# A change to a kernel

A Trainium2 kernel in raw Bass for eight cores. Each change is traced through the code before it is run; then its result is given, and at the end why.

## The inputs

From the reference program:

~~~python
D_MODEL = 1024
BATCH = 16
SEQ = 4096
DEPTH = 2
ATTN_WIDTH = D_MODEL // 2
ATTN_HEAD_DIM = 64
N_ATTN_HEADS = ATTN_WIDTH // ATTN_HEAD_DIM
Q_BLOCK = 128
SSM_WIDTH = D_MODEL // 4
SSM_GROUP_CH = 16
SSM_GROUPS = SSM_WIDTH // SSM_GROUP_CH
SSM_STATE = 64
POOL_WIDTH = D_MODEL // 4
POOL_WINDOWS = (2, 4, 8, 16)
POOL_GROUPS = len(POOL_WINDOWS)
POOL_CH = POOL_WIDTH // POOL_GROUPS
N_BRANCHES = 3
D_FF = 4 * D_MODEL
NORM_EPS = 1e-6
IN_SPLITS = (ATTN_WIDTH, ATTN_WIDTH, ATTN_WIDTH, N_ATTN_HEADS, SSM_WIDTH, POOL_WIDTH, N_BRANCHES * D_MODEL)
IN_COLS = sum(IN_SPLITS)
IN_OFFSETS = tuple(int(o) for o in np.cumsum(IN_SPLITS)[:-1])
def setup_inputs(seed: int = 0) -> dict:
    key = jax.random.key(seed)
    ks = jax.random.split(key, 32)
    f32 = jnp.float32
    L = DEPTH
    nrm = lambda k, shape, scale: jax.random.normal(k, shape, f32) * scale
    a_im_base = math.pi * jnp.arange(SSM_STATE, dtype=f32)
    return {
        'x': nrm(ks[0], (BATCH, SEQ, D_MODEL), 1.0),
        'mix_norm': 1.0 + nrm(ks[1], (L, D_MODEL), 0.02),
        'w_in': nrm(ks[2], (L, D_MODEL, IN_COLS), D_MODEL ** -0.5),
        'b_forget': jax.random.uniform(ks[3], (L, N_ATTN_HEADS), f32, 1.0, 5.0),
        'q_norm': 1.0 + nrm(ks[4], (L, ATTN_HEAD_DIM), 0.02),
        'k_norm': 1.0 + nrm(ks[5], (L, ATTN_HEAD_DIM), 0.02),
        'ssm_a_re': -0.5 + nrm(ks[6], (L, SSM_GROUPS, SSM_STATE), 0.01),
        'ssm_a_im': a_im_base + nrm(ks[7], (L, SSM_GROUPS, SSM_STATE), 0.01),
        'ssm_log_dt': jax.random.uniform(ks[8], (L, SSM_GROUPS), f32, math.log(1e-3), math.log(1e-1)),
        'ssm_b_re': nrm(ks[9], (L, SSM_GROUPS, SSM_STATE, SSM_GROUP_CH), (2 * SSM_GROUP_CH) ** -0.5),
        'ssm_b_im': nrm(ks[10], (L, SSM_GROUPS, SSM_STATE, SSM_GROUP_CH), (2 * SSM_GROUP_CH) ** -0.5),
        'ssm_c_re': nrm(ks[11], (L, SSM_GROUPS, SSM_GROUP_CH, SSM_STATE), SSM_STATE ** -0.5),
        'ssm_c_im': nrm(ks[12], (L, SSM_GROUPS, SSM_GROUP_CH, SSM_STATE), SSM_STATE ** -0.5),
        'ssm_d': nrm(ks[13], (L, SSM_WIDTH), 1.0),
        'w_glu': nrm(ks[14], (L, SSM_WIDTH, 2 * SSM_WIDTH), SSM_WIDTH ** -0.5),
        'pool_w': nrm(ks[15], (L, POOL_GROUPS, POOL_CH, POOL_CH), POOL_CH ** -0.5),
        'pool_scale': 1.0 + nrm(ks[16], (L, POOL_WIDTH), 0.02),
        'w_br_attn': nrm(ks[17], (L, ATTN_WIDTH, D_MODEL), ATTN_WIDTH ** -0.5),
        'w_br_ssm': nrm(ks[18], (L, SSM_WIDTH, D_MODEL), SSM_WIDTH ** -0.5),
        'w_br_pool': nrm(ks[19], (L, POOL_WIDTH, D_MODEL), POOL_WIDTH ** -0.5),
        'b_gate': nrm(ks[20], (L, N_BRANCHES * D_MODEL), 0.01),
        'w_out': nrm(ks[21], (L, D_MODEL, D_MODEL), D_MODEL ** -0.5),
        'mlp_norm': 1.0 + nrm(ks[22], (L, D_MODEL), 0.02),
        'w_up': nrm(ks[23], (L, D_MODEL, D_FF), D_MODEL ** -0.5),
        'w_down': nrm(ks[24], (L, D_FF, D_MODEL), D_FF ** -0.5),
    }
~~~

## The kernel

This version passes the check below. Parts that the changes do not touch are left out, as marked.

~~~python
import contextlib
import math
import numpy as np
import concourse.bass as bass
import concourse.mybir as mybir
from concourse.bass_utils import run_bass_kernel_spmd
F32 = mybir.dt.float32
BF16 = mybir.dt.bfloat16
ALU = mybir.AluOpType
AF = mybir.ActivationFunctionType
AX = mybir.AxisListType
D = 1024
DEPTH = 2
DFF = 4096
# ... lines 15 to 31 left out
        self.eng, self.idx, self.fn, self.deps, self.dma = eng, idx, fn, deps, dma
# ... lines 33 to 57 left out
    def op(self, eng, fn, reads=(), writes=(), dma=False):
        reads = [self._b(x) for x in reads]
        writes = [self._b(x) for x in writes]
        deps = {}
        for b in reads:
            if b.w is not None:
                deps[id(b.w)] = b.w
        for b in writes:
            if b.w is not None:
                deps[id(b.w)] = b.w
            for o in b.r.values():
                deps[id(o)] = o
        o = Op(eng, len(self.q[eng]), fn, list(deps.values()), dma)
        if dma:
            i = self.ndma[eng]
            self.ndma[eng] += 1
            o.sem = (eng, i % N_DMA_SEMS)
            o.semval = 16 * (i // N_DMA_SEMS + 1)
        self.q[eng].append(o)
        for b in reads:
            key = ("dma", eng, o.idx) if dma else eng
            b.r[key] = o
        for b in writes:
            b.w = o
            b.r = {}
        for d in o.deps:
            if not d.dma:
                d.needs_inc = True
        return o
    def dma(self, eng, out, in_, reads=(), writes=(), **kw):
        return self.op(eng, lambda e: e.dma_start(out=out, in_=in_, **kw), reads, writes, dma=True)
# ... lines 89 to 152 left out
class View:
# ... lines 154 to 159 left out
        self.seen = set()
# ... lines 161 to 163 left out
    def zone(self, off, end):
        pos = [int(off * 1024)]
        lim = int(end * 1024)
        def sb(name, shape, dtype, names=None):
            n = 1
            for d in shape[1:]:
                n *= d
            nb = n * (2 if dtype == BF16 else 4)
            nb = (nb + 31) // 32 * 32
            a = pos[0]
            pos[0] = a + nb
            assert pos[0] <= lim, (self.pfx, name, pos[0], lim)
            iv = (a, a + nb)
            self.ivs.append(iv)
            if names is None:
                self.gen.append(iv)
            else:
                for x in names:
                    self.special[x] = iv
            ap = self.c.arena[0:shape[0], a // 4:(a + nb) // 4]
            if dtype != F32:
                ap = ap.bitcast(dtype)
            ap = ap[:, 0:n]
            if len(shape) > 2:
                ks = ["a%d" % i for i in range(len(shape) - 1)]
                ap = ap.rearrange("p (" + " ".join(ks) + ") -> p " + " ".join(ks),
                                  **{k: d for k, d in zip(ks, shape[1:])})
            return ap
        return sb
    def resolve(self, names):
        out = []
        for n in names:
# ... lines 196 to 199 left out
            else:
                if n not in self.seen:
                    self.seen.add(n)
                    if n in self.special:
                        sn = self.c.snapshot([self.special[n]], self)
                    else:
                        if self.snap is None:
                            self.snap = self.c.snapshot(self.gen, self)
                        sn = self.snap
# ... lines 209 to 213 left out
    def op(self, eng, fn, reads=(), writes=(), dma=False):
        o = self.base.op(eng, fn, self.resolve(reads), self.resolve(writes), dma)
        self.last[("d",) + o.sem if dma else eng] = o
        return o
    def dma(self, eng, out, in_, reads=(), writes=(), **kw):
        return self.op(eng, lambda e: e.dma_start(out=out, in_=in_, **kw), reads, writes, dma=True)
# ... lines 220 to 226 left out
    def ps(self, bank, nb=1):
# ... lines 228 to 237 left out
def make_identity(s, ident, name="ident"):
    s.op("pool", lambda e: e.memset(ident[:], 1.0), writes=[name])
    s.op("pool", lambda e: e.affine_select(out=ident[:], in_=ident[:], pattern=[[-1, 128]],
                                           compare_op=ALU.is_equal, fill=0.0, base=0, channel_multiplier=1),
         reads=[name], writes=[name])
# ... lines 243 to 247 left out
def phase_a(c, l, NSEQ, S, x_d, P, scr, xname):
    s = View(c, f"a{l}.", {"pA0": [0], "pA1": [1], "pA2": [2], "pA3": [3], "pN0": [4], "pN1": [5], "pP": [6],
                           "pC": [7]})
    TT = 512
    NTS = S // TT
    NT = NSEQ * NTS
# ... lines 254 to 262 left out
    gcol = z("gcol", [128, 8], F32, ["gcol"])
# ... lines 264 to 266 left out
    ident = z("ident", [128, 128], BF16, ["ident"])
    identf = z("identf", [128, 128], F32, ["identf"])
# ... lines 269 to 279 left out
    hT = [h0, z("hT1", [128, 8, TT], BF16)]
# ... lines 281 to 296 left out
    mul, add, sub = ALU.mult, ALU.add, ALU.subtract
    def load(i):
        if i < NT:
            s.dma("sp", X[i % 2][:], x_d[:, i * TT:(i + 1) * TT].rearrange("(k p) t -> p k t", p=128),
                  reads=xname(i), writes=[f"X{i % 2}"])
    load(0)
    s.dma("act", gcol[:], P["mix_norm"][l].rearrange("(kc p) -> p kc", p=128), writes=["gcol"],
          allow_slow_non_contiguous=True)
# ... lines 305 to 317 left out
    for i, nm in ((0, "q_norm"), (1, "k_norm")):
# ... lines 319 to 328 left out
    def consts():
# ... lines 330 to 337 left out
    def make_mt():
        for g, w in enumerate(POOL_WINDOWS):
# ... lines 340 to 347 left out
            TT_(s, "pool", MT[:, g * 3 + 0, :], mtmp[:], identf[:], sub, ["mtmp", "identf"], ["MT"])
            TS(s, "dve", mrat[:], iot[:], 1.0, add, ["iot"], ["mrat"])
            s.op("dve", lambda e: e.reciprocal(out=mrat[:], in_=mrat[:]), reads=["mrat"], writes=["mrat"])
            TS(s, "dve", mrat[:], mrat[:], float(w), mul, ["mrat"], ["mrat"], scalar2=1.0, op1=ALU.max)
            TT_(s, "dve", mrat[:], mrat[:], mtmp[:], mul, ["mrat", "mtmp"], ["mrat"])
            TT_(s, "dve", MT[:, g * 3 + 2, :], mrat[:], identf[:], sub, ["mrat", "identf"], ["MT"])
# ... lines 354 to 357 left out
                 reads=["mtmp"], writes=["mtmp"])
            CP(s, "pool", MT[:, g * 3 + 1, :], mtmp[:], ["mtmp"], ["MT"])
    ctr = {"a": 0, "n": 0, "v": 0, "q": 0}
    def front(i):
        if i >= NT:
# ... lines 363 to 376 stand in the diff
        if i == 0:
            PN, pn = pA[0], "pA0"
        else:
            PN, pn = pN[ctr["n"] % 2], f"pN{ctr['n'] % 2}"
            ctr["n"] += 1
        MM(s, PN[:], onesf[:], A0[:], ["onesf", "acc0"], [pn])
        ACTF(s, lnx[:], PN[:], AF.Ln, [pn], ["lnx"], scale=1.0 / D, bias=EPS)
        ACTF(s, R[:], lnx[:], AF.Exp, ["lnx"], ["R"], scale=-0.5)
        yield
        H, hn = hT[i % 2], f"hT{i % 2}"
        for kc in range(8):
            s.op("dve", lambda e, kc=kc: e.scalar_tensor_tensor(
                out=H[:, kc, :], in0=Xt[:, kc, :], scalar=gcol[:, kc:kc + 1], in1=R[:], op0=mul, op1=mul),
                reads=[xn, "gcol", "R"], writes=[hn])
            yield
        s.dma("sp", scr["hT"][:, i * TT:(i + 1) * TT].rearrange("(k p) t -> p k t", p=128), H[:], reads=[hn],
              writes=[f"@hT{i}"])
        load(i + 2)
        yield
    def back(i):
        if i < 0 or i >= NT:
            return
        q_, tq = divmod(i, NTS)
# ... lines 400 to 420 left out
        for kc in range(2):
            for g in (2 * kc, 2 * kc + 1):
                po = 64 * (g % 2)
# ... lines 424 to 454 left out
        (i, isk, n, PA, pan, SQ, sn) = item
# ... lines 456 to 470 left out
    def do_slot(i, kind, n):
# ... lines 472 to 487 left out
        elif kind == "u":
# ... lines 489 to 492 left out
            CP(s, "act" if n == 0 else "dve", U[:, n],
# ... lines 494 to 498 left out
        elif kind == "f":
            for kc in range(8):
                MM(s, PA[:, 0:264], H[:, kc, 128 * n:128 * n + 128], win[:, kc, 1536:1800], ["winv", "winp", hn], [pan],
                   start=(kc == 0), stop=(kc == 7))
            TT_(s, "dve", fl[b][:, n, :], PA[:, 0:8], bfg[:], add, [pan, "bfg"], [f"fl{b}"])
            CP(s, "dve", ub[b][:, n, :], PA[:, 8:264], [pan], [f"ub{b}"])
        else:
            for kc in range(8):
                MM(s, PA[:], H[:, kc, 128 * n:128 * n + 128], win[:, kc, 1024:1536], ["winv", hn], [pan],
                   start=(kc == 0), stop=(kc == 7))
            CP(s, "act", vst[0][:, :, n, :], PA[:].rearrange("p (h c) -> p h c", h=8), [pan], ["vst"])
            if n == 3:
                s.dma("sp", scr["v"][q_, :, :, tq * 4:tq * 4 + 4, :].rearrange("h p j c -> p h (j c)"),
                      vst[0][:].rearrange("p h j c -> p h (j c)"), reads=["vst"], writes=[f"@v{q_}_{tq}"])
    def step(gens):
        for g in list(gens):
            try:
# ... lines 516 to 524 stand in the diff
        gens = [back(i - 1), front(i + 1)]
        if i < NT:
            for sl in slots(i):
                do_slot(*sl)
                if len(pend) > 1 or (pend and sl[1] == "u"):
                    norm(pend.pop(0))
# ... lines 531 to 533 left out
def make_scratch(nc, NSEQ, S):
    T = NSEQ * S
    QT = SSM_QT
    shapes = {
        "qT": ([NSEQ, 8, 64, S], BF16), "kT": ([NSEQ, 8, 64, S], BF16), "c3": ([NSEQ, 8, 3, S], BF16),
        "v": ([NSEQ, 8, 128, S // 128, 64], BF16), "hT": ([D, T], BF16), "h2T": ([D, T], BF16),
        "su": ([NSEQ, 16, 8, 16, S // QT, QT // 8], F32), "gy": ([NSEQ, 16, 8, 16, S // 8], BF16),
# ... lines 541 to 547 stand in the diff
PARAM_SHAPES = {
    "mix_norm": [DEPTH, D], "w_in": [DEPTH, D, INC], "b_forget": [DEPTH, NH], "q_norm": [DEPTH, DH],
    "k_norm": [DEPTH, DH], "ssm_a_re": [DEPTH, 16, 64], "ssm_a_im": [DEPTH, 16, 64], "ssm_log_dt": [DEPTH, 16],
    "ssm_b_re": [DEPTH, 16, 64, 16], "ssm_b_im": [DEPTH, 16, 64, 16], "ssm_c_re": [DEPTH, 16, 16, 64],
    "ssm_c_im": [DEPTH, 16, 16, 64], "ssm_d": [DEPTH, 256], "w_glu": [DEPTH, 256, 512],
    "pool_w": [DEPTH, 4, 64, 64], "pool_scale": [DEPTH, 256], "w_br_attn": [DEPTH, 512, D],
    "w_br_ssm": [DEPTH, 256, D], "w_br_pool": [DEPTH, 256, D], "b_gate": [DEPTH, 3 * D],
    "w_out": [DEPTH, D, D], "mlp_norm": [DEPTH, D], "w_up": [DEPTH, D, DFF], "w_down": [DEPTH, DFF, D],
# ... lines 556 to 558 left out
def TT_(s, eng, out, in0, in1, op, reads, writes):
    return s.op(eng, lambda e: e.tensor_tensor(out=out, in0=in0, in1=in1, op=op), reads, writes)
def TS(s, eng, out, in0, scalar1, op0, reads, writes, scalar2=None, op1=None):
    if op1 is None:
        return s.op(eng, lambda e: e.tensor_scalar(out=out, in0=in0, scalar1=scalar1, scalar2=None, op0=op0),
                    reads, writes)
    return s.op(eng, lambda e: e.tensor_scalar(out=out, in0=in0, scalar1=scalar1, scalar2=scalar2, op0=op0, op1=op1),
                reads, writes)
def ACTF(s, out, in_, func, reads, writes, scale=1.0, bias=None):
    if bias is None:
        return s.op("act", lambda e: e.activation(out=out, in_=in_, func=func, scale=scale), reads, writes)
    return s.op("act", lambda e: e.activation(out=out, in_=in_, func=func, scale=scale, bias=bias), reads, writes)
def CP(s, eng, out, in_, reads, writes):
    if eng == "act":
        return s.op("act", lambda e: e.copy(out=out, in_=in_), reads, writes)
    return s.op(eng, lambda e: e.tensor_copy(out=out, in_=in_), reads, writes)
def MM(s, out, lhsT, rhs, reads, writes, start=True, stop=True):
    return s.op("pe", lambda e: e.matmul(out, lhsT=lhsT, rhs=rhs, start=start, stop=stop), reads, writes)
def TR(s, out, in_, ident, reads, writes):
    return s.op("pe", lambda e: e.transpose(out=out, in_=in_, identity=ident), reads, writes)
# ... lines 579 to 592 left out
def run_gens(gens):
    gens = list(gens)
    while gens:
        for g in list(gens):
            try:
                next(g)
            except StopIteration:
                gens.remove(g)
def ssm_background(c, l, NSEQ, S, P, scr):
    s = View(c, f"g{l}.", {"bg0": [6], "bg1": [7]})
    bgp = [c.ps(6), c.ps(7)]
    sb = s.zone(66, 194)
    NTS = S // SSM_QT
    QT = SSM_QT
    JQ = QT // 64
    NQ = S // QT
    NS = S // 64
    NC8 = S // 8
    mul, add, sub = ALU.mult, ALU.add, ALU.subtract
    identf = sb("identf", [128, 128], F32)
    ident = sb("identb", [128, 128], BF16)
    acol = sb("acol", [128, 3, 8], F32)
# ... lines 615 to 620 stand in the diff
    RWr = sb("RWr", [128, 8, 65], F32)
    RWi = sb("RWi", [128, 8, 65], F32)
    tA = [[sb(f"tA{i}{j}", [128, 512], F32) for j in range(2)] for i in range(2)]
    bst = sb("bst", [128, 2, 8, 16], F32)
    bb = sb("bb", [128, 2, 8, 16], F32)
# ... lines 626 to 629 left out
    C0 = [sb(f"C0{i}", [128, 2, 128], BF16) for i in range(2)]
# ... lines 631 to 647 left out
    YS = [sb(f"YS{i}", [128, 2, QT], BF16) for i in range(2)]
    bk = [0]
    def bank():
        i = bk[0] % 2
        bk[0] += 1
# ... lines 653 to 659 stand in the diff
              P["ssm_log_dt"][l:l + 1, :].rearrange("o (k gl) -> o k gl", gl=2)[:, :, gl].partition_broadcast(64),
              writes=[f"acol2{gl}"], allow_slow_non_contiguous=True)
    for i in range(2):
# ... lines 663 to 679 stand in the diff
        TS(s, "dve", wglu[:, kc, 256:512], tA[0][kc][:, 256:512], 0.5, mul, [f"tA0{kc}"], ["wglu"])
    def setup():
        are, aim, dt = acol[:, 0, :], acol[:, 1, :], acol[:, 2, :]
        ardt, w, sn, cs, mag, t1, t2, den, cfr, cfi, nr = (sm[:, i, :] for i in range(11))
        ACTF(s, dt, dt, AF.Exp, ["acol20", "acol21"], ["acol"])
        TT_(s, "dve", ardt, are, dt, mul, ["acol", "acol0"], ["ardt"])
        TT_(s, "dve", w, aim, dt, mul, ["acol", "acol1"], ["w"])
        yield
        ACTF(s, mag, ardt, AF.Exp, ["ardt"], ["mag"])
        sincos(s, "dve", w, sn, cs, t1, t2, ["w"], "0")
# ... lines 690 to 692 left out
        TT_(s, "dve", abi, sn, mag, mul, ["sin0", "mag"], ["PW"])
        TS(s, "dve", nr, abr, -1.0, add, ["PW"], ["nr"])
        TT_(s, "dve", t1, are, are, mul, ["acol0", "sc10", "cos0"], ["ta"])
        TT_(s, "dve", t2, aim, aim, mul, ["acol1", "sc20", "cos0"], ["tb"])
        TT_(s, "dve", den, t1, t2, add, ["ta", "tb"], ["den"])
        s.op("dve", lambda e: e.reciprocal(out=den, in_=den), reads=["den"], writes=["den"])
        yield
        TT_(s, "dve", cfr, nr, are, mul, ["nr", "acol0", "acol1"], ["cfr"])
        TT_(s, "dve", t1, abi, aim, mul, ["PW", "acol0", "acol1"], ["ta"])
# ... lines 702 to 717 left out
        PB, pbn = bank()
        for part in range(2):
# ... lines 720 to 725 left out
        for part in range(2):
# ... lines 727 to 795 left out
        def mats(k):
            z = k % 2
            for part in range(2):
                PB, pbn = bank()
# ... lines 800 to 809 left out
            for gl in range(2):
                rr = slice(64 * gl, 64 * gl + 64)
                for half in range(2):
                    PB, pbn = bank()
                    if half == 0:
# ... lines 815 to 819 left out
                        for part in range(2):
                            MM(s, PB[:, 128:512], BP[z][rr, part, 56:64, :].rearrange("p e c -> p (e c)"),
                               wCA[z][rr, part, 0:24, :].rearrange("p e c -> p (e c)"), [f"BP{z}", f"wCA{z}"], [pbn],
                               start=False, stop=(part == 1))
                    else:
                        for part in range(2):
                            MM(s, PB[:], BP[z][rr, part, 56:64, :].rearrange("p e c -> p (e c)"),
                               wCA[z][rr, part, 24:56, :].rearrange("p e c -> p (e c)"), [f"BP{z}", f"wCA{z}"], [pbn],
                               start=(part == 0), stop=(part == 1))
                    yield
                    CP(s, "dve", wM[z][:, gl, 4 * half:4 * half + 4, :], PB[:].rearrange("p (d m) -> p d m", d=4),
                       [pbn], [f"wM{z}"])
# ... lines 832 to 834 left out
        yield from products(0)
        for k in range(8):
            gens = [mats(k)]
            if k + 1 < 8:
                gens.append(products(k + 1))
            while gens:
                for g in list(gens):
                    try:
                        next(g)
# ... lines 844 to 849 stand in the diff
                  scr["su"][q, 2 * gp:2 * gp + 2].rearrange("g t c Q x -> (t c) g (Q x)"),
                  reads=[f"@su{q}_{tq}_{2 * gp + g}" for tq in range(NTS) for g in range(2)], writes=[f"U_{gp}"])
        uv = U[:].rearrange("p g (Q m j) -> p g Q m j", Q=NQ, m=8)
        def loadbt(gp):
            s.dma("sp", wBT[gp % 2][:].rearrange("p a m n -> p (a m n)"), scr["wbt"][gp], reads=[f"@dbt{gp}"],
# ... lines 855 to 857 left out
        for _ in range(10):
            yield
        for gp in range(8):
            BTk, btn = wBT[gp % 2], f"wBT{gp % 2}"
            for gl in range(2):
                g = 2 * gp + gl
                for part in range(2):
                    for m in range(8):
                        MM(s, bgp[part][64 * gl:64 * gl + 64, gp * NS:(gp + 1) * NS],
                           BTk[:, part, m, 64 * gl:64 * gl + 64], uv[:, g, :, m, :], [f"U_{gp}", btn],
                           [f"bg{part}"], start=(m == 0), stop=(m == 7))
# ... lines 869 to 898 left out
    def outputs(q):
# ... lines 900 to 914 left out
        for _ in range(3):
# ... lines 916 to 934 left out
        def mms(g):
            z = (g // 2) % 2
            k, gl = divmod(g, 2)
# ... lines 938 to 968 left out
    def glu(q):
        T = U[:].rearrange("p (kc t) x -> p kc t x", kc=2)
# ... lines 971 to 973 left out
        for kc in range(2):
# ... lines 975 to 980 left out
        for _ in range(8):
            yield
        for Q in range(NQ):
            O, on = YS[Q % 2], f"YS{Q % 2}"
            for kc2 in range(2):
                B, bn = bank()
                A, an = bank()
                for (dstp, dn, off) in ((B, bn, 256), (A, an, 0)):
                    for kc in range(2):
                        MM(s, dstp[:, 0:QT], wglu[:, kc, off + 128 * kc2:off + 128 * kc2 + 128],
                           T[:, kc, :, Q * 64:(Q + 1) * 64], ["wglu"] + tn, [dn], start=(kc == 0), stop=(kc == 1))
                ACTF(s, sg[kc2][:], B[:, 0:QT], AF.Tanh, [bn], [f"sg{kc2}"], scale=0.5)
                yield
                s.op("dve", lambda e, kc2=kc2, A=A: e.scalar_tensor_tensor(
                    out=W_[kc2][:], in0=sg[kc2][:], scalar=1.0, in1=A[:, 0:QT], op0=add, op1=mul),
                    reads=[f"sg{kc2}", an], writes=[f"W_{kc2}"])
                CP(s, "pool", O[:, kc2, :].rearrange("p (j m t) -> p t m j", m=8, t=8),
                   W_[kc2][:].rearrange("p (t m j) -> p t m j", t=8, m=8), [f"W_{kc2}"], [on])
                yield
            s.dma("sp", scr["yssmT"][q, :, Q * QT:(Q + 1) * QT].rearrange("(kc p) t -> p kc t", p=128), O[:],
                  reads=[on], writes=[f"@ys{q}_{Q}"])
            yield
# ... lines 1003 to 1008 stand in the diff
        yield from glu(q)
SSM_QT = 512
def phase_b(c, l, NSEQ, S, P, scr, precast):
    s = View(c, f"b{l}.", {"pS0": [0, 1], "pS1": [2, 3], "pO0": [4], "pO1": [5]})
    NJ = S // 128
    NI = NJ // 4
    NTS = S // 512
    sb = s.zone(0, 66)
    ident = sb("ident", [128, 128], BF16)
    msk = sb("msk", [128, 256], BF16)
    vh = [sb(f"vh{i}", [128, NJ, 128], BF16) for i in range(2)]
    qT = [sb(f"qT{i}", [128, S], BF16) for i in range(2)]
    kT = [sb(f"kT{i}", [128, S], BF16) for i in range(2)]
# ... lines 1022 to 1024 left out
    oc_ = [sb(f"oc{i}", [128, 512], F32) for i in range(2)]
# ... lines 1026 to 1030 left out
    def load(g):
        if g >= len(heads):
            return
        q_, h = heads[g]
        b = g % 2
        s.dma("sp", kT[b][0:64, :], scr["kT"][q_, h], reads=[f"@k{q_}_{t}_{h // 2}" for t in range(NTS)],
              writes=[f"kT{b}"])
        s.dma("sp", qT[b][0:64, :], scr["qT"][q_, h], reads=[f"@q{q_}_{t}_{h // 2}" for t in range(NTS)],
              writes=[f"qT{b}"])
        s.dma("sp", qT[b][96:99, :], scr["c3"][q_, h], reads=[f"@c{q_}_{t}" for t in range(NTS)], writes=[f"qc{b}"])
# ... lines 1041 to 1051 stand in the diff
                                           fill=0.0, base=-128, channel_multiplier=-1), reads=["msk"], writes=["msk"])
    TS(s, "dve", msk[:], msk[:], -1.0, ALU.add, ["msk"], ["msk"], scalar2=1.0e30, op1=ALU.mult)
    LOOK = 2
    pairs = []
    for g, (q_, h) in enumerate(heads):
        for i4 in range(NI):
            for jp in range(2 * i4 + 2):
                pairs.append((g, q_, h, i4, jp))
    def stage1(t):
# ... lines 1061 to 1065 left out
        for u in range(2):
            j = 2 * jp + u
            jj = j - 4 * i4
            MM(s, PS[:, u * 512 + c0:u * 512 + 512], kT[b][:, j * 128:(j + 1) * 128],
               qT[b][:, i4 * 512 + c0:(i4 + 1) * 512], [f"qT{b}", f"kT{b}", f"qc{b}", f"kc{b}"], [psn], start=True,
               stop=(jj < 0))
            if jj >= 0:
                MM(s, PS[:, u * 512 + c0:u * 512 + jj * 128 + 128], ident[:], msk[:, 128 - 128 * u:256],
                   ["ident", "msk"], [psn], start=False, stop=True)
        ACTF(s, PT[:, :, c0:512], PS[:].rearrange("p (u x) -> p u x", u=2)[:, :, c0:512], AF.Exp, [psn], [ptn])
    def stage2(t):
# ... lines 1077 to 1081 left out
        for u in range(2):
            j = 2 * jp + u
            cb = 128 * max(0, j - 4 * i4)
            MM(s, PO[:, cb:512], vh[b][:, j, :], PT[:, u, cb:512], [ptn, f"vh{b}"], [pon],
               start=(j == 0), stop=(j == 4 * i4 + 3))
        if jp == 2 * i4 + 1:
            Y, yn = yb[gi % 2], f"yb{gi % 2}"
            OC, ocn = oc_[gi % 2], f"oc{gi % 2}"
            CP(s, "dve", OC[:], PO[:], [pon], [ocn])
            s.op("dve", lambda e: e.reciprocal(out=rc[:], in_=OC[64:128, :]), reads=[ocn], writes=["rc"])
            TT_(s, "dve", Y[:], OC[0:64, :], rc[:], ALU.mult, [ocn, "rc"], [yn])
            s.dma("pool", scr["yattnT"][q_, h * 64:(h + 1) * 64, i4 * 512:(i4 + 1) * 512], Y[:], reads=[yn],
# ... lines 1094 to 1102 stand in the diff
    done = 0
    alive = True
    pre = list(precast)
# ... lines 1106 to 1159 stand in the diff
    pbr = [c.ps(2), c.ps(3), c.ps(4)]
    po = [c.ps(5), c.ps(6)]
    pss = c.ps(7)
    mul, add, sub = ALU.mult, ALU.add, ALU.subtract
    def load(i):
        if i >= NT:
            return
        q_, tq = divmod(i, NTS)
        b = i % 2
        ts = slice(tq * TT, (tq + 1) * TT)
        s.dma("sp", hT[b][:], scr["hT"][:, i * TT:(i + 1) * TT].rearrange("(k p) t -> p k t", p=128),
              reads=[f"@hT{i}"], writes=[f"hT{b}"])
        s.dma("sp", yT[b][:, 0:4, :], scr["yattnT"][q_, :, ts].rearrange("(k p) t -> p k t", p=128),
              reads=[f"@ya{q_}_{h}_{tq}" for h in range(8)], writes=[f"ya{b}"])
        s.dma("sp", yT[b][:, 4:6, :], scr["yssmT"][q_, :, ts].rearrange("(k p) t -> p k t", p=128),
              reads=[f"@ys{q_}_{tq}"], writes=[f"ys{b}"])
        s.dma("sp", yT[b][:, 6:8, :], scr["ypoolT"][q_, :, ts].rearrange("(k p) t -> p k t", p=128),
              reads=[f"@yp{q_}_{tq}"], writes=[f"yp{b}"])
    def loadx(i):
        if i < NT:
            s.dma("sp", X[i % 2][:], x_d[:, i * TT:(i + 1) * TT].rearrange("(k p) t -> p k t", p=128),
                  reads=xname(i), writes=[f"X{i % 2}_{oc}" for oc in range(8)])
    wsrc = scr["wg"].rearrange("(k p) n -> p k n", p=128)
    wgd = [f"@wg{k}" for k in range(8)]
    def loadwg(m2):
        for b in range(3):
            o = b * D + 256 * m2
            s.dma("sp", wgs[m2][:, :, b, :], wsrc[:, :, o:o + 256], reads=wgd, writes=[f"wg{b}_{m2}"])
# ... lines 1188 to 1206 stand in the diff
    for hf in range(2):
        s.dma("sp", wout[:, :, 512 * hf:512 * hf + 512],
# ... lines 1209 to 1226 stand in the diff
        H, hn = hT[b2], f"hT{b2}"
        cs = slice(mc * 128, mc * 128 + 128)
        z = (i * 8 + mc) % 2
        Y = yT[b2]
        for b in range(3):
            PG, pgn = pg[ng[0] % 2], f"pg{ng[0] % 2}"
            ng[0] += 1
            for kc in range(8):
                MM(s, PG[:], wgs[mc // 2][:, kc, b, 128 * (mc % 2):128 * (mc % 2) + 128], H[:, kc, :], [f"wg{b}_{mc // 2}", hn], [pgn], start=(kc == 0),
                   stop=(kc == 7))
            G, gn = gt[b][z], f"gt{b}{z}"
            s.op("act", lambda e, G=G, PG=PG, b=b: e.activation(out=G[:], in_=PG[:], func=AF.Sigmoid, scale=1.0,
                                                                bias=bgc[:, b * 8 + mc:b * 8 + mc + 1]),
                 reads=[pgn, "bgc"], writes=[gn])
            wt, wn, k0, nk, yn = ((wba, "wba", 0, 4, f"ya{b2}"), (wbs, "wbs", 4, 2, f"ys{b2}"),
                                  (wbp, "wbp", 6, 2, f"yp{b2}"))[b]
            for kc in range(nk):
                MM(s, pbr[b][:], wt[:, kc, cs], Y[:, k0 + kc, :], [wn, yn], [f"pbr{b}"], start=(kc == 0),
# ... lines 1245 to 1247 left out
        TT_(s, "pool", g0[:], g0[:], g1[:], add, [f"gt0{z}", f"gt1{z}"], [f"gt0{z}"])
        TT_(s, "pool", mrg[b2][:, mc, :], g0[:], g2[:], add, [f"gt0{z}", f"gt2{z}"], [f"mrg{b2}"])
    def outp(i, oc):
# ... lines 1251 to 1253 left out
        for kc in range(8):
# ... lines 1255 to 1257 left out
        SQ, sn = sqx[oc % 2], f"sqx{oc % 2}"
# ... lines 1259 to 1275 left out
        for kc in kcs:
# ... lines 1277 to 1298 left out
def phase_mlp(c, l, T, x_d, scr, xout_d, hook):
    s = View(c, f"m{l}.", {"pu0": [0], "pu1": [1], "pu2": [2], "pu3": [3], "pd0": [4], "pd1": [5], "pd2": [6],
                           "pd3": [7]})
    TT = 512
    NT = T // TT
    z = s.zone(0, 66)
    hT = [z("hT0", [128, 8, TT], BF16, ["hT0"]), z("hT1", [128, 8, TT], BF16)]
    actT = z("actT", [128, 32, TT], BF16)
# ... lines 1307 to 1309 left out
    z = s.zone(70, 134)
    wup = [z(f"wup{g}", [128, 8, 512], BF16, [f"wup{g}"]) for g in range(8)]
    z = s.zone(134, 198)
    wdn = z("wdn", [128, 32, D], BF16)
    pu = [c.ps(i) for i in range(4)]
    pd = [c.ps(4 + i) for i in range(4)]
    def load(i):
        if i < NT:
            s.dma("sp", hT[i % 2][:], scr["h2T"][:, i * TT:(i + 1) * TT].rearrange("(k p) t -> p k t", p=128),
                  reads=[f"@h2_{i}"], writes=[f"hT{i % 2}"])
    def loadup(g):
        s.dma("sp", wup[g][:], scr["wup"].rearrange("(k p) n -> p k n", p=128)[:, :, 512 * g:512 * g + 512],
              reads=[f"@wup{k}" for k in range(8)], writes=[f"wup{g}"])
    load(0)
    for g in range(4):
        loadup(g)
    yield "pre"
# ... lines 1327 to 1336 stand in the diff
        for fc in range(32):
            Pb, pb = pu[fc % 4], f"pu{fc % 4}"
            for kc in range(8):
                MM(s, Pb[:], wup[fc // 4][:, kc, 128 * (fc % 4):128 * (fc % 4) + 128], H[:, kc, :],
                   [f"wup{fc // 4}", hn], [pb], start=(kc == 0), stop=(kc == 7))
            A, an = actT[:, fc, :], f"actT{fc}"
            R, rn = rl[fc % 3], f"rl{fc % 3}"
            ACTF(s, R[:], Pb[:], AF.Relu, [pb], [rn])
            TT_(s, "dve", A, R[:], Pb[:], ALU.mult, [pb, rn], [an])
    def down(i, post):
        ring = []
        def loadr(oc):
            z = nr[0] % NX
            nr[0] += 1
            s.dma("sp", xr[z][:], x_d[oc * 128:(oc + 1) * 128, i * TT:(i + 1) * TT], reads=[f"@xc{l}_{i}"],
                  writes=[f"xr{z}"])
            ring.append(z)
        for oc in range(4):
            loadr(oc)
        for oc in range(8):
# ... lines 1357 to 1363 stand in the diff
                  writes=[f"@x{l + 1}_{i}_{oc}"])
            if oc + 4 < 8:
                loadr(oc + 4)
            if post is not None:
                for _ in range(2):
                    if post is not None and next(post) == "main":
                        post = None
        if post is not None:
            upto(post, "main")
    for i in range(NT):
        up(i)
        load(i + 2)
        down(i, hook() if hook is not None and i == NT - 1 else None)
        yield i
def upto(gen, mark):
    for v in gen:
        if v == mark:
            return True
    return False
def precasts(l, P, scr):
    out = []
    for k in range(8):
        rr = slice(128 * k, 128 * k + 128)
# ... lines 1387 to 1393 stand in the diff
    for k in range(8):
        rr = slice(128 * k, 128 * k + 128)
        out.append((scr["wup"][rr, :], P["w_up"][l, rr, :], f"@wup{k}"))
    for k in range(8):
        rr = slice(512 * k, 512 * k + 512)
        out.append((scr["wdn"][rr, :], P["w_down"][l, rr, :], f"@wdn{k}"))
    if l + 1 < DEPTH:
        for k in range(8):
            rr = slice(128 * k, 128 * k + 128)
            out.append((scr["win"][rr, :], P["w_in"][l + 1, rr, 0:2056], f"@win{k}"))
    return out
def build_full(NSEQ, S, depth=DEPTH):
    T = NSEQ * S
    NT = T // 512
    nc = bass.Bass("TRN2", target_bir_lowering=False)
    x = nc.dram_tensor("x", [D, T], F32, kind="ExternalInput").ap()
    y = nc.dram_tensor("y", [D, T], F32, kind="ExternalOutput").ap()
    P = declare_params(nc)
    scr = make_scratch(nc, NSEQ, S)
    xa = scr["xa"]
    with contextlib.ExitStack() as es:
        c = Ctx(nc, es)
        nxt = [None]
        for l in range(depth):
            xin = x if l == 0 else xa
            def xname(i, l=l):
                return [f"@x{l}_{i}_{oc}" for oc in range(8)] if l else []
            a = nxt[0] if l else phase_a(c, l, NSEQ, S, xin, P, scr, xname)
# ... lines 1422 to 1433 stand in the diff
            upto(cgen, NT - 1)
            upto(m, "pre")
            upto(cgen, None)
            upto(m, None)
# ... lines 1438 to 1440 left out
def make_in_map(inputs, cid, NSEQ):
    x = np.asarray(inputs["x"], dtype=np.float32)
    S = x.shape[1]
    m = {"x": np.ascontiguousarray(x[cid * NSEQ:(cid + 1) * NSEQ].reshape(NSEQ * S, D).T)}
# ... lines 1445 to 1447 left out
def read_out(y, NSEQ, S):
    return np.asarray(y).T.reshape(NSEQ, S, D)
def kernel(**inputs):
    B, S, _ = np.asarray(inputs["x"]).shape
    NSEQ = B // NCORES
    key = (NSEQ, S)
    if key not in _NC_CACHE:
        _NC_CACHE[key] = build_full(NSEQ, S)
# ... lines 1456 to 1462 left out
~~~

## The check

Each version is built for the chip and then run in the instruction-level simulator with its race detector on. The run must end, and the outputs must be finite and agree with the reference within bounds. A version can fail by a data race, a semaphore race, a deadlock, NaN or inf, wrong values, a read of memory that it has not written, or a refusal by the build. The simulator fills memory that was never written with NaN and refuses most reads of bytes that still belong to an earlier tile.

## Change 1, to the kernel above

~~~diff
--- before.py
+++ after.py
@@ -363,14 +363,15 @@
             return
         Xt, xn = X[i % 2], f"X{i % 2}"
         A0, A1 = acc
+        ae = "dve" if l == 0 and i == 0 else "pool"
         for j in range(4):
             SQ, sn = sqx[0], "sqx"
             ACTF(s, SQ[:], Xt[:, 2 * j:2 * j + 2, :], AF.Square, [xn], [sn])
             if j == 0:
-                TT_(s, "pool", A0[:], SQ[:, 0, :], SQ[:, 1, :], add, [sn], ["acc0"])
+                TT_(s, ae, A0[:], SQ[:, 0, :], SQ[:, 1, :], add, [sn], ["acc0"])
             else:
-                TT_(s, "pool", A1[:], SQ[:, 0, :], SQ[:, 1, :], add, [sn], ["acc1"])
-                TT_(s, "pool", A0[:], A0[:], A1[:], add, ["acc0", "acc1"], ["acc0"])
+                TT_(s, ae, A1[:], SQ[:, 0, :], SQ[:, 1, :], add, [sn], ["acc1"])
+                TT_(s, ae, A0[:], A0[:], A1[:], add, ["acc0", "acc1"], ["acc0"])
             yield
         for _ in range(3):
             yield
@@ -516,9 +517,12 @@
                 next(g)
             except StopIteration:
                 gens.remove(g)
+    if l == 0:
+        load(1)
     yield from front(0)
     yield "main"
-    load(1)
+    if l:
+        load(1)
     consts()
     make_mt()
     for i in range(NT + 1):
@@ -541,7 +545,7 @@
         "yattnT": ([NSEQ, 512, S], BF16), "yssmT": ([NSEQ, 256, S], BF16), "ypoolT": ([NSEQ, 256, S], BF16),
         "xa": ([D, T], F32), "wm": ([8, 128, 2048], BF16), "wca": ([8, 128, 2048], BF16),
         "wbt": ([8, 128, 2048], BF16), "win": ([D, 2056], BF16), "wg": ([D, 3 * D], BF16), "wba": ([512, D], BF16),
-        "wbs": ([256, D], BF16), "wbr": ([256, D], BF16), "wout": ([D, D], BF16), "wup": ([D, DFF], BF16),
+        "wbs": ([256, D], BF16), "wbp": ([256, D], BF16), "wout": ([D, D], BF16), "wup": ([D, DFF], BF16),
         "wdn": ([DFF, D], BF16),
     }
     return {k: nc.dram_tensor("scr_" + k, shp, dt).ap() for k, (shp, dt) in shapes.items()}
@@ -615,6 +619,7 @@
     sm = sb("sm", [128, 11, 8], F32)
     R64 = sb("R64", [128, 6, 2, 8], F32)
     dcol = sb("dcol", [128, 16], F32)
+    pscol = sb("pscol", [128, 2], F32)
     wglu = sb("wglu", [128, 2, 512], BF16)
     PWr = sb("PWr", [128, 8, 65], F32)
     PWi = sb("PWi", [128, 8, 65], F32)
@@ -653,7 +658,7 @@
         return bgp[i], f"bg{i}"
     s.dma("sp", acol[:, 0, :], P["ssm_a_re"][l].rearrange("(k gl) n -> (gl n) k", gl=2), writes=["acol0"],
           allow_slow_non_contiguous=True)
-    s.dma("act", acol[:, 1, :], P["ssm_a_im"][l].rearrange("(k gl) n -> (gl n) k", gl=2), writes=["acol1"],
+    s.dma("sp", acol[:, 1, :], P["ssm_a_im"][l].rearrange("(k gl) n -> (gl n) k", gl=2), writes=["acol1"],
           allow_slow_non_contiguous=True)
     for gl in range(2):
         s.dma("sp", acol[64 * gl:64 * gl + 64, 2, :],
@@ -663,17 +668,20 @@
         s.op("dve", lambda e, i=i: e.memset(cn[i], 0.0), writes=[f"uf{i}"])
         s.op("dve", lambda e, i=i: e.memset(bz[i][:], 0.0), writes=[f"bz{i}"])
     for part, nm in ((0, "ssm_b_re"), (1, "ssm_b_im")):
-        s.dma("act", bst[:, part, :, :], P[nm][l].rearrange("(k gl) n c -> (gl n) k c", gl=2), writes=[f"bst{part}"])
+        s.dma("sp", bst[:, part, :, :], P[nm][l].rearrange("(k gl) n c -> (gl n) k c", gl=2), writes=[f"bst{part}"])
     for part, nm in ((0, "ssm_c_re"), (1, "ssm_c_im")):
         for gl in range(2):
             s.dma("sp", cn[part][16 * gl:16 * gl + 16, :, 64 * gl:64 * gl + 64],
                   P[nm][l].rearrange("(k gl) c n -> gl c k n", gl=2)[gl], writes=[f"uf{part}"])
     dsrc = P["ssm_d"][l].rearrange("(g c) -> c g", c=16)
     for tt in range(8):
-        s.dma("act", dcol[16 * tt:16 * tt + 16, :], dsrc, writes=[f"dcol{tt}"], allow_slow_non_contiguous=True)
+        s.dma("sp", dcol[16 * tt:16 * tt + 16, :], dsrc, writes=[f"dcol{tt}"], allow_slow_non_contiguous=True)
     for kc in range(2):
         s.dma("sp", tA[0][kc][:], P["w_glu"][l, kc * 128:(kc + 1) * 128, :], writes=[f"tA0{kc}"])
+    s.dma("sp", pscol[:], P["pool_scale"][l].rearrange("(kc p) -> p kc", p=128), writes=["pscol"],
+          allow_slow_non_contiguous=True)
     make_identity(s, ident, "identb")
+    yield "loaded"
     CP(s, "dve", identf[:], ident[:], ["identb"], ["identf"])
     for kc in range(2):
         TS(s, "dve", wglu[:, kc, 0:256], tA[0][kc][:, 0:256], 0.25, mul, [f"tA0{kc}"], ["wglu"])
@@ -844,6 +852,37 @@
                     except StopIteration:
                         gens.remove(g)
                 yield
+    def fold():
+        BD = bst[:].rearrange("p a k c -> p (a k c)").rearrange("p (a n) -> p a n", a=2)
+        BDT = C0[0]
+        wr = [tA[0][kc][:].bitcast(BF16) for kc in range(2)]
+        wp = [tA[1][kc][:].bitcast(BF16) for kc in range(2)]
+        s.op("dve", lambda e: e.memset(BD, 0.0), writes=["bst0", "bst1"])
+        for kc in range(2):
+            s.dma("pool", wr[kc], P["w_br_pool"][l, kc * 128:(kc + 1) * 128, :], writes=[f"tA0{kc}"])
+        for g in range(4):
+            o = 64 * (g % 2)
+            s.dma("sp", BD[o:o + 64, g // 2, o:o + 64], P["pool_w"][l, g], reads=["bst0", "bst1"], writes=[f"BD{g}"])
+        for _ in range(16):
+            yield
+        PB, pbn = bank()
+        for kc in range(2):
+            TR(s, PB[:, kc * 128:(kc + 1) * 128], BD[:, kc, :], identf[:],
+               ["bst0", "bst1", f"BD{2 * kc}", f"BD{2 * kc + 1}", "identf"], [pbn])
+        yield
+        for kc in range(2):
+            TS(s, "dve", BDT[:, kc, :], PB[:, kc * 128:(kc + 1) * 128], pscol[:, kc:kc + 1], mul, [pbn, "pscol"],
+               ["C00"])
+        yield
+        for kc in range(2):
+            for hf in range(2):
+                PB, pbn = bank()
+                MM(s, PB[:], BDT[:, kc, :], wr[kc][:, hf * 512:(hf + 1) * 512], ["C00", f"tA0{kc}"], [pbn])
+                yield
+                CP(s, "dve", wp[kc][:, hf * 512:(hf + 1) * 512], PB[:], [pbn], [f"tA1{kc}"])
+                yield
+            s.dma("sp", scr["wbp"][kc * 128:(kc + 1) * 128, :], wp[kc], reads=[f"tA1{kc}"], writes=[f"@wbp{kc}"])
+        yield
     def states(q):
         for gp in range(8):
             s.dma("pool", U[:, 2 * gp:2 * gp + 2, :],
@@ -1003,6 +1042,7 @@
         s.op("dve", lambda e: e.memset(W_[0][:, 0:1], 0.0), writes=unames + tn + ["W_0"])
     s.op("dve", lambda e: e.memset(sm[:, 0, 0:1], 0.0), reads=[f"dcol{tt}" for tt in range(8)], writes=["dcol", "ardt"])
     yield from setup()
+    yield from fold()
     for q in range(NSEQ):
         yield from states(q)
         yield from outputs(q)
@@ -1041,11 +1081,22 @@
         s.dma("sp", kT[b][64:67, :], scr["c3"][q_, h], reads=[f"@c{q_}_{t}" for t in range(NTS)], writes=[f"kc{b}"])
         s.dma("sp", vh[b][:, :, 0:64], scr["v"][q_, h], reads=[f"@v{q_}_{t}" for t in range(NTS)], writes=[f"vh{b}"])
     for i in range(2):
-        s.op("dve", lambda e, i=i: e.memset(qT[i][64:128, :], 0.0), writes=[f"qT{i}", f"qc{i}"])
-        s.op("dve", lambda e, i=i: e.memset(kT[i][64:128, :], 0.0), writes=[f"kT{i}", f"kc{i}"])
-        s.op("dve", lambda e, i=i: e.memset(qT[i][64:67, :], -1.0), writes=[f"qT{i}", f"qc{i}"])
-        s.op("dve", lambda e, i=i: e.memset(kT[i][96:99, :], 1.0), writes=[f"kT{i}", f"kc{i}"])
-        s.op("pool", lambda e, i=i: e.memset(vh[i][:], 1.0), writes=[f"vh{i}"])
+        for T_, nm, cm in ((qT, "qT", "qc"), (kT, "kT", "kc")):
+            for hf in range(2):
+                o = slice(hf * S // 2, (hf + 1) * S // 2)
+                s.op("pool", lambda e, i=i, T_=T_, o=o: e.memset(T_[i][:, o], 0.0), writes=[f"{nm}{i}", f"{cm}{i}"])
+                yield "init"
+        for hf in range(2):
+            o = slice(hf * NJ // 2, (hf + 1) * NJ // 2)
+            s.op("pool", lambda e, i=i, o=o: e.memset(vh[i][:, o], 1.0), writes=[f"vh{i}"])
+            yield "init"
+        for T_, nm, cm in ((qT, "qT", "qc"), (kT, "kT", "kc")):
+            r, v = (64, -1.0) if nm == "qT" else (96, 1.0)
+            for hf in range(2):
+                o = slice(hf * S // 2, (hf + 1) * S // 2)
+                s.op("dve", lambda e, i=i, T_=T_, o=o, r=r, v=v: e.memset(T_[i][r:r + 3, o], v),
+                     writes=[f"{nm}{i}", f"{cm}{i}"])
+                yield "init"
     make_identity(s, ident)
     s.op("pool", lambda e: e.memset(msk[:], 1.0), writes=["msk"])
     s.op("pool", lambda e: e.affine_select(out=msk[:], in_=msk[:], pattern=[[1, 256]], compare_op=ALU.is_ge,
@@ -1094,9 +1145,10 @@
                   writes=[f"@ya{q_}_{h}_{i4}"])
             if i4 == NI - 1:
                 load(g + 2)
-    yield "pre"
+    yield "consts"
     load(0)
     load(1)
+    yield "pre"
     bg = ssm_background(c, l, NSEQ, S, P, scr)
     nb = len(pairs)
     n_steps = BG_STEPS if S == 4096 else 1
@@ -1106,54 +1158,59 @@
     for t in range(nb + LOOK):
         if t < nb:
             stage1(t)
-        while alive and (done < (t + 1) * n_steps / nb):
+        while alive and (done < 1 or done < (t - BG_DELAY) * n_steps / nb):
             try:
                 next(bg)
                 done += 1
             except StopIteration:
                 alive = False
+                while pre:
+                    dst, srcw, nm = pre.pop(0)
+                    s.dma("pool", dst, srcw, writes=[nm])
+                yield "bgdone"
         if pre and t % 16 == 8:
             dst, srcw, nm = pre.pop(0)
             s.dma("pool", dst, srcw, writes=[nm])
         if t >= LOOK:
             stage2(t - LOOK)
-    for _ in bg:
-        pass
-    for dst, srcw, nm in pre:
-        s.dma("pool", dst, srcw, writes=[nm])
+    if alive:
+        for _ in bg:
+            pass
+        for dst, srcw, nm in pre:
+            s.dma("pool", dst, srcw, writes=[nm])
+        yield "bgdone"
 BG_STEPS = 600
+BG_DELAY = 32
 def phase_c(c, l, NSEQ, S, x_d, xout_d, P, scr, xname):
     s = View(c, f"c{l}.", {"pg0": [0], "pg1": [1], "pbr0": [2], "pbr1": [3], "pbr2": [4], "po0": [5], "po1": [6],
                            "pss": [7]})
     TT = 512
     NTS = S // TT
     NT = NSEQ * NTS
-    z = s.zone(0, 70)
-    hT = [z(f"hT{i}", [128, 8, TT], BF16) for i in range(2)]
-    yT = [z(f"yT{i}", [128, 8, TT], BF16) for i in range(2)]
+    z0 = s.zone(0, 70)
+    def z(name, shape, dt, names=None):
+        return z0(name, shape, dt, names or [name])
+    hT = [None, z("hT1", [128, 8, TT], BF16)]
+    yT = [None, z("yT1", [128, 8, TT], BF16, ["ya1", "ys1", "yp1"])]
     gt = [[z(f"gt{b}{i}", [128, TT], F32) for i in range(2)] for b in range(3)]
     mrg = [z(f"mrg{i}", [128, 8, TT], BF16) for i in range(2)]
     sqx = [z(f"sqx{i}", [128, TT], F32) for i in range(2)]
     acc = z("acc", [128, TT], F32)
     lnx = z("lnx", [128, TT], F32)
     R = z("R", [128, TT], F32)
+    h2 = z("h2", [128, 8, TT], BF16)
     z = s.zone(70, 194)
     wgs = [None] + [z(f"wg{m}", [128, 8, 3, 256], BF16) for m in range(1, 4)]
     wout = z("wout", [128, 8, D], BF16)
     X = [z(f"X{i}", [128, 8, TT], F32) for i in range(2)]
-    h2 = z("h2", [128, 8, TT], BF16)
+    hT[0] = z("hT0", [128, 8, TT], BF16)
+    yT[0] = z("yT0", [128, 8, TT], BF16)
     wba = z("wba", [128, 4, D], BF16)
     wbs = z("wbs", [128, 2, D], BF16)
     wbp = z("wbp", [128, 2, D], BF16)
-    wbr = z("wbr", [128, 2, D], BF16)
     bgc = z("bgc", [128, 24], F32)
     gcol = z("gcol", [128, 8], F32)
-    ident = z("ident", [128, 128], BF16)
-    identf = z("identf", [128, 128], F32)
     onesf = z("onesf", [128, 128], F32)
-    BD = z("BD", [128, 2, 128], F32)
-    BDT = z("BDT", [128, 2, 128], BF16)
-    pscol = z("pscol", [128, 2], F32)
     z = s.zone(194, 206)
     wgs[0] = z("wg0", [128, 8, 3, 256], BF16, [f"wg{b}_0" for b in range(3)])
     pg = [c.ps(0), c.ps(1)]
@@ -1188,19 +1245,13 @@
     loadwg(0)
     yield "pre"
     load(0)
-    s.dma("act", wba[:], scr["wba"].rearrange("(k p) n -> p k n", p=128), reads=["@wba"], writes=["wba"])
-    s.dma("act", wbs[:], scr["wbs"].rearrange("(k p) n -> p k n", p=128), reads=["@wbs"], writes=["wbs"])
-    s.dma("act", bgc[:], P["b_gate"][l].rearrange("(n p) -> p n", p=128), writes=["bgc"],
+    s.dma("sp", wba[:], scr["wba"].rearrange("(k p) n -> p k n", p=128), reads=["@wba"], writes=["wba"])
+    s.dma("sp", bgc[:], P["b_gate"][l].rearrange("(n p) -> p n", p=128), writes=["bgc"],
           allow_slow_non_contiguous=True)
-    s.dma("act", gcol[:], P["mlp_norm"][l].rearrange("(kc p) -> p kc", p=128), writes=["gcol"],
+    s.dma("sp", wbs[:], scr["wbs"].rearrange("(k p) n -> p k n", p=128), reads=["@wbs"], writes=["wbs"])
+    s.dma("sp", wbp[:], scr["wbp"].rearrange("(k p) n -> p k n", p=128), reads=["@wbp0", "@wbp1"], writes=["wbp"])
+    s.dma("sp", gcol[:], P["mlp_norm"][l].rearrange("(kc p) -> p kc", p=128), writes=["gcol"],
           allow_slow_non_contiguous=True)
-    s.dma("act", pscol[:], P["pool_scale"][l].rearrange("(kc p) -> p kc", p=128), writes=["pscol"],
-          allow_slow_non_contiguous=True)
-    s.op("dve", lambda e: e.memset(BD[:], 0.0), writes=["BD"])
-    for g in range(4):
-        o = 64 * (g % 2)
-        s.dma("act", BD[o:o + 64, g // 2, o:o + 64], P["pool_w"][l, g], reads=["BD"], writes=[f"BD{g}"])
-    s.dma("act", wbr[:], scr["wbr"].rearrange("(k p) n -> p k n", p=128), reads=["@wbr"], writes=["wbr"])
     for m2 in range(1, 4):
         loadwg(m2)
     loadx(0)
@@ -1209,18 +1260,9 @@
               scr["wout"].rearrange("(k p) n -> p k n", p=128)[:, :, 512 * hf:512 * hf + 512], reads=["@wout0", "@wout1"],
               writes=[f"wout{hf}"])
     loadx(1)
+    yield "weights"
     load(1)
     s.op("dve", lambda e: e.memset(onesf[:], 1.0), writes=["onesf"])
-    make_identity(s, ident)
-    CP(s, "dve", identf[:], ident[:], ["ident"], ["identf"])
-    for kc in range(2):
-        TR(s, pss[:, kc * 128:(kc + 1) * 128], BD[:, kc, :], identf[:], ["BD", f"BD{2 * kc}", f"BD{2 * kc + 1}", "identf"], ["pss"])
-        s.op("act", lambda e, kc=kc: e.activation(out=BDT[:, kc, :], in_=pss[:, kc * 128:(kc + 1) * 128], func=AF.Copy,
-                                                  scale=pscol[:, kc:kc + 1]), reads=["pss", "pscol"], writes=["BDT"])
-    for kc in range(2):
-        for hf in range(2):
-            MM(s, po[hf][:], BDT[:, kc, :], wbr[:, kc, hf * 512:(hf + 1) * 512], ["BDT", "wbr"], [f"po{hf}"])
-            CP(s, "act" if hf else "dve", wbp[:, kc, hf * 512:(hf + 1) * 512], po[hf][:], [f"po{hf}"], ["wbp"])
     ng = [0]
     def mcs(i, mc):
         b2 = i % 2
@@ -1327,10 +1369,10 @@
     for g in range(4, 8):
         loadup(g)
     load(1)
-    for f4 in range(8):
-        s.dma("sp", wdn[:, 4 * f4:4 * f4 + 4, :],
-              scr["wdn"][512 * f4:512 * f4 + 512, :].rearrange("(k p) n -> p k n", p=128), reads=[f"@wdn{f4}"],
-              writes=[f"wdn{f4}"])
+    for cb in range(4):
+        o = slice(256 * cb, 256 * cb + 256)
+        s.dma("sp", wdn[:, :, o], scr["wdn"].rearrange("(k p) n -> p k n", p=128)[:, :, o],
+              reads=[f"@wdn{k}" for k in range(8)], writes=[f"wdn{cb}"])
     nr = [0]
     def up(i):
         H, hn = hT[i % 2], f"hT{i % 2}"
@@ -1357,7 +1399,7 @@
             z = ring[oc]
             Pb, pb = pd[oc % 4], f"pd{oc % 4}"
             for fc in range(32):
-                MM(s, Pb[:], wdn[:, fc, oc * 128:(oc + 1) * 128], actT[:, fc, :], [f"actT{fc}", f"wdn{fc // 4}"], [pb],
+                MM(s, Pb[:], wdn[:, fc, oc * 128:(oc + 1) * 128], actT[:, fc, :], [f"actT{fc}", f"wdn{oc // 2}"], [pb],
                    start=(fc == 0), stop=(fc == 31))
             TT_(s, "dve", xr[z][:], Pb[:], xr[z][:], ALU.add, [pb, f"xr{z}"], [f"xr{z}"])
             s.dma("sp", xout_d[oc * 128:(oc + 1) * 128, i * TT:(i + 1) * TT], xr[z][:], reads=[f"xr{z}"],
@@ -1387,7 +1429,6 @@
         out.append((scr["wg"][rr, :], P["w_in"][l, rr, 2056:5128], f"@wg{k}"))
     out.append((scr["wba"], P["w_br_attn"][l], "@wba"))
     out.append((scr["wbs"], P["w_br_ssm"][l], "@wbs"))
-    out.append((scr["wbr"], P["w_br_pool"][l], "@wbr"))
     for k in range(2):
         rr = slice(512 * k, 512 * k + 512)
         out.append((scr["wout"][rr, :], P["w_out"][l, rr, :], f"@wout{k}"))
@@ -1422,12 +1463,23 @@
             if not l:
                 upto(a, "main")
             b = phase_b(c, l, NSEQ, S, P, scr, precasts(l, P, scr))
-            upto(a, NT - 2)
-            upto(b, "pre")
+            NTS = S // 512
+            upto(a, 0)
+            mark = "init"
+            for i in range(1, NT - 1):
+                upto(a, i)
+                for _ in range(4 if S == 4096 else 40):
+                    if mark == "init":
+                        mark = next(b)
+                if i == NT - 2:
+                    while mark != "consts":
+                        mark = next(b)
+                    upto(b, "pre")
             upto(a, None)
             cgen = phase_c(c, l, NSEQ, S, xin, xa, P, scr, xname)
+            upto(b, "bgdone")
+            upto(cgen, "weights")
             upto(b, None)
-            upto(cgen, "pre")
             m = phase_mlp(c, l, T, xa, scr, y if l == depth - 1 else xa, None if l == depth - 1 else (
                 lambda l=l: nxt.__setitem__(0, phase_a(c, l + 1, NSEQ, S, xa, P, scr, lambda i: [
                     f"@x{l + 1}_{i}_{oc}" for oc in range(8)])) or nxt[0]))
~~~

### Trace

1. The diff, in order.
- `front`: engine `ae` for the square sums of tile 0, layer 0 (`acc0`, `acc1`).
- Phase a: `load(1)` moves before `front(0)` when `l == 0`.
- Scratch: `wbr` becomes `wbp`, [256, D].
- Background: `pscol` added; five kinds of loads move from act to sp; `yield "loaded"`; new `fold()` on `bst`, `C0[0]`, `tA`, banks 6 and 7.
- Phase b: 20 memset pieces with yields, "consts" mark, `BG_DELAY`, "bgdone".
- Phase c: zones rearranged, fold block removed, `wbp` loaded, "weights" mark.
- MLP: `wdn` loaded in 4 column blocks.
- `precasts` loses `wbr`; the driver interleaves b with a, and c's weight loads with b's tail.

2. `ae` and `load(1)`. Could dve and pool collide on `acc0`? Both engines use the names `sqx`, `acc0`, `acc1`, and `op` adds the last writer and the readers of each name, whatever the engine. The early `load(1)` writes X[1] under `X1`, with `xname(1)` an empty list at layer 0. No earlier view has used the arena there. Closed by the name records.

3. Phase b memsets. Do the regions still hold what the DMAs expect? S = 4096: `hf*S//2` gives 0, 2048, 4096. qT and kT are zeroed over 128 partitions on pool, then qT rows 64:67 become -1 and kT rows 96:99 become 1, on dve, under both names. Loads write rows 0:64, qT 96:99 and kT 64:67. NJ = 32 gives vh halves 0:16 and 16:32. Every byte read by the 128-row matmul is written, and the values are those of the old code.

4. Driver counts. NSEQ = 2, NT = 16, trips i = 1 to 14. There are 2 × (4 + 2 + 4) = 20 "init" yields. Trips 1 to 5 take 20, trip 6 takes "consts" and stops. At i = 14 `upto(b, "pre")` issues `load(0)` and `load(1)`. Their `@k0_t_0`, `@q`, `@c0_t`, `@v0_t` names for t = 0 to 7 need a's tiles of the first sequence, which are issued by then if the heads list starts with sequence 0; that list is left out. The old code loaded at the same place.

5. The generic snapshot of b is now taken at a's i = 1. Does phase a later touch 0 to 66? Front-only buffers would have been dead at the old point, so that point alone closes nothing. Phase a's zones are left out. Its first part runs beside the MLP's last `down`, which keeps hT, actT and xr in zone 0 to 66, and this points to zones above, though it does not prove them. Nothing printed shows an overlap. For layer 1, the earlier snapshot still follows `upto(m, None)`.

6. Queue order. Can the moved sp DMAs close a cycle? `op` only collects operations already recorded, and each queue runs in recorded order, so every edge points backwards. C's `load(0)` may hold sp until its `@ya` sources land, but those writers are already recorded ahead of it. No cycle arises.

7. When does "bgdone" come relative to sequence 0's outputs? Pairs: 16 heads × 72 = 1152. `done < (t - 32)*600/1152`. At t = 0 one step runs, up to "loaded". Sequence 0 ends its stage 2 near t = 578, where about 284 steps have run. The background contains setup, fold and both sequences, paced for 600. At t = 1153 the allowance is 583; if more remain, the `if alive` block drains them. So C's `load(0)` finds `@ya0_h_0`, `@ys0_0`, `@yp0_0` with writers. All `pre` entries are flushed before the mark, so `@wba`, `@wg`, `@wout` also exist.

8. Phase c beside b's tail. Before "weights" it writes wg0 (194 to 206) and generics in 70 to 194: hT0, yT0, wba, wbs, wbp, wgs, X, wout, bgc, gcol. B's remaining work is bounded to 0 to 66 by the zone assert, and the background in 66 to 194 is wholly recorded. Is anything in 0 to 70 covered only by that early generic snapshot? `z` passes `names or [name]`, so each is special. Used names `hT1`, `ya1`, `ys1`, `yp1`, `gt{b}{z}`, `mrg{b2}`, `sqx{...}` match. Those of acc, lnx, R and h2 are left out. `load(1)` comes after "weights", after `upto(b, None)`.

9. Space. Zone 70 to 194: wgs 36 KiB, wout 16, X 32, hT0 8, yT0 8, wba 8, wbs 4, wbp 4, total 116 KiB plus 640 bytes, under 124. Zone 0 to 70: 8 + 8 + 12 + 16 + 4 + 6 + 8 = 62 KiB. The background grows by 32 bytes; its total cannot be formed.

10. `fold` operands. `bst` holds 2 × 8 × 16 = 256 floats, so BD is [128, 2, 128]. The memset writes `bst0`, `bst1`, the names of the loads. Each of four DMAs fills a 64 × 64 diagonal block and depends on the memset. `tA[0][kc]` as BF16 is 1024 wide; the fp32-to-bf16 DMA goes from pool, and the Trainium skill (DMA: Bandwidth & Descriptors) says casting belongs to that path. Two fp32 transposes write columns 0:128 and 128:256 of one bank. The second clears written-bits, not data, as the Trainium skill (PSUM) states, and neither accumulates, so both survive. `TS` reads PSUM on dve, with `pscol` loaded earlier.

11. Fold ordering and value. `C00`, `tA0{kc}`, `tA1{kc}` match the allocation names; setup's uses of C0 are left out. The four products alternate bg0 and bg1, each copied by dve under the bank name before reuse. The kc = 0 and kc = 1 store DMAs read `tA1{kc}` and write `@wbp{kc}`; C reads both names. The product BD·diag(scale)·w_br_pool equals the removed block's. Whether later background buffers share tA under other names is in left-out lines.

12. Removed block: `ident`, `identf`, BD, BDT, wbr and pscol go with it; the printed rest of C uses none. `pss` and `po` stay.

13. MLP. Block cb covers columns 256·cb to 256·cb + 255. oc = 0, 1 read `wdn0`, oc = 6, 7 read `wdn3`: oc // 2 matches. Each block reads all eight `@wdn{k}`. Per DMA, 128 × 32 runs of 512 bytes over 16 engines give 256 each, below the limit.

14. Weighing: no printed line gives a fault. The riskiest new access is C's loads into 70 to 194 while b still runs, closed by the "bgdone" mark after the background's last recorded operation and by the per-name snapshots of zone 0 to 70. Residual doubt sits in the hidden names of steps 5, 8 and 11. The forecast is a pass.

Verdict before the run: it passes the check (chance of passing: 77 in 100).

### Result

The version passed the check.

## Why change 1 passed

A near version failed with a data race:

~~~text
RaceCondition: Serialization hazard (Pool instruction with Q7 core 0 writing SBUF partitions 64-79 then Pool instruction with Q7 core 4 writing SBUF partitions 64-79): the earlier instruction is Pool instruction #66 and engine Pool is only synchronized with Pool instructions through #65 when the current instruction issues; two Q7 cores both reading, or both writing, the same 16 SBUF partitions at the same time can corrupt data and hang the Pool engine (seen on trn2 hardware). Make the Pool engine wait for the earlier instruction's completion before it issues the current one.
Earlier instruction:
[cut]
~~~

From that version to this one:

~~~diff
--- before.py
+++ after.py
@@ -1085,11 +1085,5 @@
             for hf in range(2):
                 o = slice(hf * S // 2, (hf + 1) * S // 2)
-                s.op("pool", lambda e, i=i, T_=T_, o=o: e.memset(T_[i][64:128, o], 0.0), writes=[f"{nm}{i}", f"{cm}{i}"])
-                yield "init"
-            r, v = (64, -1.0) if nm == "qT" else (96, 1.0)
-            for hf in range(2):
-                o = slice(hf * S // 2, (hf + 1) * S // 2)
-                s.op("pool", lambda e, i=i, T_=T_, o=o, r=r, v=v: e.memset(T_[i][r:r + 3, o], v),
-                     writes=[f"{nm}{i}", f"{cm}{i}"])
+                s.op("pool", lambda e, i=i, T_=T_, o=o: e.memset(T_[i][:, o], 0.0), writes=[f"{nm}{i}", f"{cm}{i}"])
                 yield "init"
         for hf in range(2):
@@ -1097,4 +1091,11 @@
             s.op("pool", lambda e, i=i, o=o: e.memset(vh[i][:, o], 1.0), writes=[f"vh{i}"])
             yield "init"
+        for T_, nm, cm in ((qT, "qT", "qc"), (kT, "kT", "kc")):
+            r, v = (64, -1.0) if nm == "qT" else (96, 1.0)
+            for hf in range(2):
+                o = slice(hf * S // 2, (hf + 1) * S // 2)
+                s.op("dve", lambda e, i=i, T_=T_, o=o, r=r, v=v: e.memset(T_[i][r:r + 3, o], v),
+                     writes=[f"{nm}{i}", f"{cm}{i}"])
+                yield "init"
     make_identity(s, ident)
     s.op("pool", lambda e: e.memset(msk[:], 1.0), writes=["msk"])
@@ -1164,4 +1165,7 @@
             except StopIteration:
                 alive = False
+                while pre:
+                    dst, srcw, nm = pre.pop(0)
+                    s.dma("pool", dst, srcw, writes=[nm])
                 yield "bgdone"
         if pre and t % 16 == 8:
@@ -1173,7 +1177,7 @@
         for _ in bg:
             pass
+        for dst, srcw, nm in pre:
+            s.dma("pool", dst, srcw, writes=[nm])
         yield "bgdone"
-    for dst, srcw, nm in pre:
-        s.dma("pool", dst, srcw, writes=[nm])
 BG_STEPS = 600
 BG_DELAY = 32
@@ -1474,5 +1478,4 @@
             upto(a, None)
             cgen = phase_c(c, l, NSEQ, S, xin, xa, P, scr, xname)
-            upto(cgen, "pre")
             upto(b, "bgdone")
             upto(cgen, "weights")
~~~

In a Pool compute instruction the Q7 cores are counted from the operand's start partition. Two unordered Pool instructions with different starts can therefore put different cores on the same 16 partitions, whatever bytes they touch. This rule comes from the message; the Trainium skill (GPSIMD Engine Reference) adds that consecutive Pool instructions are no barrier between cores.

The near version put `memset(T_[i][64:128, o], 0.0)` and `memset(T_[i][r:r + 3, o], v)` on pool. With start 64, core 0 writes 64-79. In the later Pool instruction core 4 writes 64-79, which fits start 0. Nothing in `op` orders them here, where they share no name. The pair is likely the fourth piece of the first burst, the qT `-1.0` memset, and the next phase a Pool operation. The message's operands are cut.

The passing version writes `memset(T_[i][:, o], 0.0)` on pool, start 0, so each core keeps its own partitions, as with `vh`. The writes starting at 64 and 96 go to "dve" under the same names, so they follow the zeros. The original kernel also kept its offset memsets on dve. Elsewhere, `fold` uses pool only for DMAs.

The trace in hindsight. The forecast was right, but no step tested the start partitions of Pool operands. Step 3 came nearest: it recorded zeroing "over 128 partitions on pool" and the offset rows on dve, and closed on values and names alone. False: step 1, "five kinds of loads move from act to sp"; in the background three statements move, for `acol1`, `bst{part}` and `dcol{tt}`. False too: step 4, "The old code loaded at the same place"; the old phase b had `yield "pre"` before `load(0)` and `load(1)`, so they were recorded only in `upto(b, None)`, after `upto(a, None)`, while the new ones are recorded at i = 14, before phase a ends. In step 7 the allowance at t = 1153 is 583.85, so the loop may run 584 steps, not 583; nothing rests on the difference. The other sums of steps 4, 7, 9 and 13 recount correctly. Steps 4, 5, 7, 8 and 11 leaned on left-out lines (phase a zones, the heads list, `outp`, setup's use of `C0`); the pass settles those doubts for the simulator only, and the chip is not run.

To carry over. When memsets move to Pool or are split there, compare each operand's start partition with those of neighbouring Pool instructions that no completion wait orders, even where their bytes are disjoint.
